# A change to a kernel

A Trainium2 kernel in raw Bass. Each change is traced through the code before it is run; then its result is given, and at the end why.

## The inputs

From the reference program:

~~~python
D_MODEL = 1024
BATCH = 1
SEQ = 256
DEPTH = 1
EPS = 1e-6
ROPE_THETA = 500000.0
Q_BLOCK = 128
MLA_HEADS = 8
MLA_Q_LORA = 256
MLA_KV_LORA = 128
MLA_NOPE = 64
MLA_ROPE = 32
MLA_V = 64
DSA_HEADS = 8
DSA_HEAD_DIM = 64
DSA_ROT = DSA_HEAD_DIM // 4
IDX_HEADS = 8
IDX_DIM = 64
IDX_ROT = IDX_DIM // 4
TOPK_MAX = 256
N_EXPERTS = 32
TOP_K = 4
D_FF = 1024
SWIGLU_LIMIT = 7.0
SWIGLU_ALPHA = 1.702
EXPERT_BLOCK = 256
IN_SPLITS = (MLA_Q_LORA, MLA_KV_LORA, MLA_ROPE,
             DSA_HEADS * DSA_HEAD_DIM, DSA_HEAD_DIM, DSA_HEAD_DIM,
             IDX_HEADS * IDX_DIM, IDX_DIM, IDX_HEADS,
             D_MODEL, D_MODEL)
D_IN = 256 + 128 + 32 + 512 + 64 + 64 + 512 + 64 + 8 + D_MODEL + D_MODEL
kernel_name = 'hybrid_mla_dsa_gated_moe_block'
_drawn_inputs = setup_inputs
def setup_inputs(seed: int = 0) -> dict:
    key = jax.random.key(seed)
    ks = jax.random.split(key, 20)
    f32 = jnp.float32
    L = DEPTH
    def nrm(k, shape, scale):
        return jax.random.normal(k, shape, f32) * scale
    def gain(k, shape):
        return 1.0 + 0.1 * jax.random.normal(k, shape, f32)
    return {
        'x': nrm(ks[0], (BATCH, SEQ, D_MODEL), 1.0),
        'positions': jnp.tile(jnp.arange(SEQ, dtype=jnp.int32)[None, :], (BATCH, 1)),
        'attn_norm_g': gain(ks[1], (L, D_MODEL)),
        'w_in': nrm(ks[2], (L, D_MODEL, D_IN), D_MODEL ** -0.5),
        'mla_q_norm_g': gain(ks[3], (L, MLA_Q_LORA)),
        'mla_w_uq': nrm(ks[4], (L, MLA_Q_LORA, MLA_HEADS * (MLA_NOPE + MLA_ROPE)), MLA_Q_LORA ** -0.5),
        'mla_kv_norm_g': gain(ks[5], (L, MLA_KV_LORA)),
        'mla_w_ukv': nrm(ks[6], (L, MLA_KV_LORA, MLA_HEADS * (MLA_NOPE + MLA_V)), MLA_KV_LORA ** -0.5),
        'w_branch_mla': nrm(ks[7], (L, MLA_HEADS * MLA_V, D_MODEL), (MLA_HEADS * MLA_V) ** -0.5),
        'w_branch_dsa': nrm(ks[8], (L, DSA_HEADS * DSA_HEAD_DIM, D_MODEL), (DSA_HEADS * DSA_HEAD_DIM) ** -0.5),
        'w_out': nrm(ks[9], (L, D_MODEL, D_MODEL), D_MODEL ** -0.5),
        'ffn_norm_g': gain(ks[10], (L, D_MODEL)),
        'router_w': nrm(ks[11], (L, D_MODEL, N_EXPERTS), D_MODEL ** -0.5),
        'router_b': nrm(ks[12], (L, N_EXPERTS), 0.01),
        'w_gate_up': nrm(ks[13], (L, N_EXPERTS, D_MODEL, 2 * D_FF), D_MODEL ** -0.5),
        'b_gate_up': nrm(ks[14], (L, N_EXPERTS, 2 * D_FF), 0.02),
        'w_down': nrm(ks[15], (L, N_EXPERTS, D_FF, D_MODEL), D_FF ** -0.5),
        'b_down': nrm(ks[16], (L, N_EXPERTS, D_MODEL), 0.02),
        'final_norm_g': gain(ks[17], (D_MODEL,)),
    }
def setup_inputs(seed=0):
    import zlib
    import numpy as np
    out = dict(_drawn_inputs(seed))
    spreads = {}
    factors = {'b_gate_up': 5.161, 'b_down': 5.973}
    for name, (base, spread) in spreads.items():
        noise = np.random.default_rng([zlib.crc32(name.encode()), seed]).standard_normal(out[name].shape)
        drawn = base * np.exp(spread * noise) if base else spread * noise
        out[name] = __import__('jax').numpy.asarray(drawn.astype(out[name].dtype))
    for name, factor in factors.items():
        out[name] = (out[name] * factor).astype(out[name].dtype)
    return out
~~~

## The kernel

This version passes the check below. Parts that the changes do not touch are left out, as marked.

~~~python
from contextlib import ExitStack
import numpy as np
import concourse.bass as bass
from concourse import mybir
ALU = mybir.AluOpType
ACT = mybir.ActivationFunctionType
AXX = mybir.AxisListType.X
F32 = mybir.dt.float32
F32R = mybir.dt.float32r
I32 = mybir.dt.int32
P = 128
TOKENS, D = 256, 1024
TT = TOKENS // P
EPS = 1e-6
# ... lines 15 to 20 left out
QK = NOPE + ROPE
HD, ROT = 64, 16
TOPK = min(256, TOKENS // 4)
GATES_AT = Q_LORA + KV_LORA + ROPE + 2 * HEADS * HD + 3 * HD + HEADS
# ... lines 25 to 29 left out
EXPERTS, EXP_K, FF = 32, 4, 1024
# ... lines 31 to 34 left out
KC = D // P
BLK = 512
UNIT = KC * BLK
HALF = BLK // 2
RING = 6
# ... lines 40 to 42 left out
SLOTS_W = 2 * UNITS
HALVED = (0, 1, 4, 5)
PARTS = {7: 2, 8: 2, 9: 4, 10: 4, 11: 4}
ORDER = (6, 7, 1, 8, 2, 3, 4, 9, 10, 5, 0, 11)
Z_UNITS = [[(C_QI, 512)], [(C_KB, 128), (C_KI, HD + HEADS)], [(C_QB, 512)], [(0, C_QB)]]
# ... lines 48 to 52 left out
WARM = (2, 1, 2)
# ... lines 54 to 73 left out
def build(nc, x, positions, attn_norm_g, w_in, mla_q_norm_g, mla_w_uq, mla_kv_norm_g, mla_w_ukv,
# ... lines 75 to 78 left out
    with ctx:
        def sb(name, shape, dt=F32, scope=ctx):
            return scope.enter_context(nc.sbuf_tensor(name, shape, dt))
        def sem(name):
            return ctx.enter_context(nc.semaphore(name))
        cst = sb("cst", [P, KEPT])
        xs = sb("x_res", [P, TT, D])
        bias_gu = sb("bias_gu", [P, EXPERTS, 16])
        stat = sb("stat", [P, 16])
# ... lines 88 to 129 left out
        sq = fb("sq", [P, D])
# ... lines 131 to 155 left out
        raw = sb("raw", [P, SLOTS_W, UNIT])
# ... lines 157 to 166 left out
        B = [ctx.enter_context(nc.psum_tensor(f"bank{i}", [P, BLK], F32)) for i in range(8)]
        ZB, TB, SB, VB = B[0:2], B[2:4], B[4:6], B[6:8]
        TURN = TB + SB
        IDX_BANKS = (SB, TB, SB)
        ACC, GU, PREP, DN = B[0:4], B[4:6], B[6], B[7]
        def const(name, rows=P):
            a = CONST_AT[name]
            if a < KEPT:
                return cst[0:rows, a:a + CONST[name]]
            return cst2[0:rows, a - KEPT:a - KEPT + CONST[name]]
        ident = const("ident")
# ... lines 178 to 189 left out
        raw_in = [sem(f"raw_in{i}") for i in range(SLOTS_W)]
# ... lines 191 to 249 left out
        wo_ps = sem("wo_ps")
        x1_ok = sem("x1_ok")
        f_sq = sem("f_sq")
        f_ms = sem("f_ms")
        f_rt = sem("f_rt")
        x1T_ps = sem("x1T_ps")
        x1T_ok = sem("x1T_ok")
# ... lines 257 to 308 left out
        w_in_v = w_in[0].rearrange("(p c) n -> p c n", c=KC)
        w_uq_v = mla_w_uq[0].rearrange("(p c) n -> p c n", c=2)
        w_ukv_v = mla_w_ukv[0]
        w_br_v = [w[0].rearrange("(c p) n -> p c n", p=P) for w in (w_branch_mla, w_branch_dsa)]
        w_out_v = w_out[0].rearrange("(c p) n -> p c n", p=P)
        w_gu_v = w_gate_up[0].rearrange("e (b p c) n -> e b p (c n)", b=2, c=4)
        w_dn_v = w_down[0].rearrange("e (b p c) n -> e b p (c n)", b=2, c=4)
        def unit(n):
            return front_raw[:, n % RING, :]
        def unit3(n, cols=BLK):
            return unit(n)[:, 0:KC * cols].rearrange("p (c n) -> p c n", c=KC)
        U_UP, U_G, U_BR, U_WO = 4, 5, 9, 11
        up_q = unit(U_UP)[:, 0:2 * HEADS * QK].rearrange("p (c n) -> p c n", c=2)
# ... lines 322 to 329 stand in the diff
            elif n == U_UP:
                eng.wait_ge(up_ps, 4)
            elif n < U_BR:
                eng.wait_ge(g_ps, 4 * (n - U_G + 1))
# ... lines 334 to 343 stand in the diff
            return raw[:, slot, :]
        def landed_part(eng, j, place, c):
            each = 4 // PARTS.get(place, 1)
            if c % each == 0 and c // each < PARTS.get(place, 1) - 1:
                eng.wait_ge(part_in[place][c // each], 16)
            elif c % each == 0:
                landed_expert(eng, j, place)
        def units_through_gate_up(i):
            if isinstance(i, int) and i == 0:
                return GU_UNITS
# ... lines 354 to 356 left out
        mT = hT
        def stepper(eng, signal):
            n = [0]
            def step(ins):
                n[0] += 1
                ins.then_inc(signal, 1)
                eng.wait_ge(signal, n[0])
# ... lines 364 to 366 left out
        def _(sp):
            sp.dma_start(xs[:, 0, :], x[0, 0:P, :]).then_inc(x_in[0], 16)
            def load_front(n):
                if n >= RING:
                    used_up(sp, n - RING)
                done = raw_in[n % RING]
                if n == 0:
                    c0, w = Z_UNITS[0][0]
                    for cs, landed in zip(Z_FIRST, (*z_part, done)):
                        sp.dma_start(unit3(0, w)[:, cs, :], w_in_v[:, cs, c0:c0 + w]).then_inc(landed, 16)
                elif n == 1:
                    at = 0
                    for c0, w in Z_UNITS[1]:
                        sp.dma_start(unit3(1, 200)[:, :, at:at + w], w_in_v[:, :, c0:c0 + w]).then_inc(done, 16)
                        at += w
                elif n < 4:
                    c0, w = Z_UNITS[n][0]
                    sp.dma_start(unit3(n, w), w_in_v[:, :, c0:c0 + w]).then_inc(done, 16)
                elif n == U_UP:
                    sp.dma_start(up_kv, w_ukv_v).then_inc(done, 16)
                    sp.dma_start(up_q, w_uq_v).then_inc(done, 16)
                elif n < U_BR:
                    c0 = GATES_AT + (n - U_G) * BLK
# ... lines 390 to 398 stand in the diff
                sp.dma_start(raw[:, slot, :], w_dn_v[e, u]).then_inc(raw_in[slot], 16)
            load_front(0)
            sp.dma_start(xs[:, 1, :], x[0, P:2 * P, :]).then_inc(x_in[1], 16)
            sp.dma_start(cst[:, P:KEPT], consts[:, P:KEPT]).then_inc(rest_in, 16)
            load_front(1)
            for q in range(4):
                sp.dma_start(bgu[q * EXPERTS:(q + 1) * EXPERTS, :], b_gate_up[0, :, q * BLK:(q + 1) * BLK]).then_inc(small_in, 16)
            sp.dma_start(g_q[:, :], mla_q_norm_g[0].rearrange("(p c) -> p c", c=2)).then_inc(small_in, 16)
            sp.dma_start(g_kv[:, :], mla_kv_norm_g[0].rearrange("(p c) -> p c", c=1)).then_inc(small_in, 16)
# ... lines 408 to 416 left out
            load_gate_up(0, 0, ORDER[0])
            sp.wait_ge(s_mx, 7)
            sp.wait_ge(pv_ps, 6)
            load_gate_up(0, 1, ORDER[1])
            used_up(sp, 7)
            load_gate_up(0, 2, ORDER[2])
            sp.wait_ge(s_mx, 12)
            load_gate_up(0, 3, ORDER[3])
            used_up(sp, 8)
            load_gate_up(1, 0, ORDER[4])
            sp.dma_start(rw[:, :, :], router_w[0].rearrange("(c p) n -> p c n", p=P)).then_inc(router_in, 16)
            for c in range(KC):
                sp.dma_start(g_ffn[:, c:c + 1], ffn_norm_g[0, c * P:(c + 1) * P].rearrange("(p a) -> p a", a=1)).then_inc(router_in, 16)
            used_up(sp, 9)
            load_gate_up(1, 1, ORDER[5])
            used_up(sp, 10)
            load_gate_up(1, 2, ORDER[6])
            load_gate_up(1, 3, ORDER[7])
            sp.wait_ge(br_ok, 2 * KC)
# ... lines 436 to 443 stand in the diff
                snap = (lambda e: e) if opening else sp.snap
                even = snap((2 * j) % EXPERTS)
                odd = snap((2 * j + 1) % EXPERTS)
                even_last = snap((2 * j + (EXPERTS - 1)) % EXPERTS)
                even_next = snap((2 * j + 2) % EXPERTS)
                def load(k, start, e, u):
                    sp.wait_ge(used, SLOTS_W * j + (k + 1 - SLOTS_W))
                    start(e, u, ORDER[k])
                def load_parts(k, src):
                    sp.wait_ge(used, SLOTS_W * j + (k + 1 - SLOTS_W))
                    n = PARTS.get(k, 1)
                    for c in range(n):
                        at = slice(c * UNIT // n, (c + 1) * UNIT // n)
                        done = part_in[k][c] if c < n - 1 else raw_in[ORDER[k]]
                        sp.dma_start(raw[:, ORDER[k], at], src(at)).then_inc(done, 16)
                def load_halves(k, e, u):
                    mid = u % 2 * UNIT + UNIT // 2
                    lead = UNIT // 4 if k == 0 else 0
                    if k == 0:
                        sp.wait_ge(quarter_used, 1)
                        sp.dma_start(raw[:, ORDER[k], 0:lead], w_gu_v[e, u // 2, :, mid - UNIT // 2:mid - UNIT // 2 + lead])\
                            .then_inc(half_in[k], 16)
                    sp.wait_ge(half_used, HALVED.index(k) + 1)
                    sp.dma_start(raw[:, ORDER[k], lead:UNIT // 2], w_gu_v[e, u // 2, :, mid - UNIT // 2 + lead:mid])\
                        .then_inc(half_in[k], 16)
                    sp.wait_ge(used, k + 1)
                    sp.dma_start(raw[:, ORDER[k], UNIT // 2:UNIT], w_gu_v[e, u // 2, :, mid:mid + UNIT // 2])\
                        .then_inc(raw_in[ORDER[k]], 16)
# ... lines 472 to 474 left out
                else:
                    load(0, load_gate_up, even, 2)
                    load(1, load_gate_up, even, 3)
                for u in range(DN_UNITS):
                    load(2 + u, load_down, even_last, u)
                if last:
                    for u in range(GU_UNITS):
                        load_parts(4 + u, lambda at: w_gu_v[odd, u // 2, :, u % 2 * UNIT + at.start:u % 2 * UNIT + at.stop])
                    for u in range(DN_UNITS):
                        load_parts(8 + u, lambda at: w_dn_v[even, u, :, at])
                    for u in range(DN_UNITS):
                        load_parts(10 + u, lambda at: w_dn_v[odd, u, :, at])
                else:
                    for u in range(GU_UNITS):
                        if opening and 4 + u in HALVED:
                            load_halves(4 + u, odd, u)
                        else:
                            load(4 + u, load_gate_up, odd, u)
                    for u in range(DN_UNITS):
                        load(8 + u, load_down, even, u)
                    for u in range(DN_UNITS):
                        load(10 + u, load_gate_up, even_next, u)
# ... lines 497 to 506 left out
            for n in range(2):
                at = slice(n * BLK, (n + 1) * BLK)
                sp.wait_ge(o_ok, n + 1)
                sp.dma_start(out[0, 0:P, at], xs[:, 0, at]).then_inc(out_done, 16)
            sp.wait_ge(o_ok, 3)
            sp.dma_start(out[0, P:2 * P, 0:BLK], xs[:, 1, 0:BLK]).then_inc(out_done, 16)
            sp.wait_ge(out_done, 16 * 2 * TT)
        @block.tensor
        def _(pe):
# ... lines 516 to 519 left out
            def turned(o, src):
                return pe.transpose(o, src, ident)
            def open_clock(n):
                for _ in range(n):
                    pe.matmul(B[6][:, 0:P], work[:, 0, 0:P], work[:, 0, 0:P], start=True, stop=True)
# ... lines 525 to 527 left out
            def turn_x(t):
                pe.wait_ge(x_in[t], 16)
                for c in range(KC):
                    tr = turned(B[2 + 2 * t + c // 4][:, (c % 4) * P:(c % 4 + 1) * P], xs[:, t, c:D:KC])
                    if c % 4 == 3:
                        tr.then_inc(hT_ps, 1)
            def spread_rstd():
                pe.wait_ge(diag_ok, TT)
                pe.wait_ge(rest_in, 16)
                for t in range(TT):
                    mm = pe.matmul(B[6][:, t * P:(t + 1) * P], const("ones"), diag[:, t, :], start=True, stop=True)
                mm.then_inc(rstd_ps, 1)
            z_n = 0
            def z_unit(n):
                nonlocal z_n
                w = sum(c for _, c in Z_UNITS[n])
                for t in range(TT):
# ... lines 545 to 548 left out
                    elif t == 0:
# ... lines 550 to 552 left out
                    for c in range(KC):
# ... lines 554 to 561 left out
                        mm = pe.matmul(ZB[t][:, 0:w], hT[:, c, t * P:(t + 1) * P], unit3(n, w)[:, c, :],
                                       start=c == 0, stop=c == KC - 1)
# ... lines 564 to 572 left out
            def pair_scores(b, banks, signal):
                t = PAIR_BATCHES[b][0]
                w, n = P * (t + 1), len(PAIR_BATCHES[b][1])
                for m in range(n):
                    for k in range(2):
                        h = PAIR_BATCHES[b + k][1][m]
                        rows = slice(HD * k, HD * k + HD)
# ... lines 580 to 594 left out
            def gate_block():
# ... lines 596 to 604 left out
                mm = gemm(ZB[g_n % 2][:, 0:TOKENS], lambda c: unit3(n)[:, c, a:a + P], lambda c: hT[:, c, :], KC)
# ... lines 606 to 611 left out
            for c in range(4):
                tr = turned(B[7][:, c * P:(c + 1) * P], bgu[:, c:BLK:4])
# ... lines 614 to 644 left out
            for t in range(TT):
                at = slice(t * P, (t + 1) * P)
                if t:
                    pe.wait_ge(up_a, 2)
                gemm(SB[0][:, 0:BLK], lambda c: c_qT[:, c, at], lambda c: up_q[:, c, 0:BLK], 2)
                gemm(SB[1][:, 0:256], lambda c: c_qT[:, c, at], lambda c: up_q[:, c, BLK:768], 2).then_inc(up_ps, 1)
# ... lines 651 to 653 left out
                for j in range(2):
                    mm = gemm(VB[j][:, :], lambda c: c_kvT[:, at], lambda c: up_kv[:, j * BLK:(j + 1) * BLK], 1)
# ... lines 656 to 680 left out
            def turn_probs(b):
# ... lines 682 to 684 left out
                for m in range(4):
                    at = (m % 2) * 2 + m // 2 if b >= 8 else m
                    tr = turned(TB[b % 2][:, at * P:(at + 1) * P], prob[:, b % 2, m * P:(m + 1) * P])
# ... lines 688 to 698 left out
            def pair_values(b):
# ... lines 700 to 703 left out
                at = (heads[0] // 2) * P
                for kt in range(t + 1):
                    for k in range(2):
                        mm = pe.matmul(VB[t][V_DIM * k:V_DIM * (k + 1), at:at + n], z_kv[:, kt, HD:2 * HD],
# ... lines 708 to 713 left out
            for b in range(12):
# ... lines 715 to 720 left out
                elif b in (8, 10):
# ... lines 722 to 737 left out
            for mc in range(KC):
                if mc >= 2:
                    pe.wait_ge(br_ok, 2 * (mc - 1) - 1)
                    branch(0, mc)
                branch(1, mc).then_inc(br_ps, 1)
            landed_front(pe, U_WO)
            landed_front(pe, U_WO + 1)
            pe.wait_ge(g_ok, 16)
            pe.wait_ge(pT_ok, 12)
            def project(t, n, chunks=range(KC)):
# ... lines 748 to 759 stand in the diff
            def logits(t, chunks=range(KC)):
                for c in chunks:
                    mm = pe.matmul(B[t][:, 0:EXPERTS], x1T[:, c, t * P:(t + 1) * P], rw[:, c, :], start=c == 0, stop=c == KC - 1)
                if KC - 1 in chunks:
                    mm.then_inc(lg_ps, 1)
            def stay_warm(n):
# ... lines 766 to 792 stand in the diff
                for q, bank in enumerate((PREP, B[0])):
                    for half in range(2):
                        at = half * BLK + q * HALF
                        mm = pe.matmul(bank[half * SLOTS:(half + 1) * SLOTS, 0:HALF], onehot[:, t, :],
                                       xs[:, t, at:at + HALF], start=t == 0, stop=t == TT - 1)
                    if t == TT - 1:
                        mm.then_inc((gath_half, gath_ps)[q], 1)
            pe.wait_ge(hot_first, 1)
            gather_first(0)
            stay_warm(WARM[1])
            ones, before = const("ones"), const("before")
            pe.wait_ge(sel_ok, TT)
            pe.matmul(B[7][:, 0:EXPERTS], ones, sel[:, 0, :], start=True, stop=False)
            pe.matmul(B[7][:, 0:EXPERTS], before, sel[:, 1, :], start=False, stop=True).then_inc(pos_ps, 1)
            for t in range(TT):
                mm = pe.matmul(B[4][:, 0:EXPERTS], ones, sel[:, t, :], start=t == 0, stop=t == TT - 1)
            mm.then_inc(tot_ps, 1)
            def gather():
                for t in range(TT):
                    for half in range(2):
                        mm = pe.matmul(PREP[half * SLOTS:(half + 1) * SLOTS, :], onehot[:, t, :],
                                       xs[:, t, half * BLK:(half + 1) * BLK], start=t == 0, stop=t == TT - 1)
# ... lines 815 to 820 left out
            stay_warm(WARM[2])
# ... lines 822 to 824 left out
            for t in range(TT):
                tr = turned(B[3][:, t * P:(t + 1) * P], gates[:, t, 0:P])
            tr.then_inc(gT_ps, 1)
            pe.wait_ge(gath_ev, 1)
            for c in range(4):
                bank = (PREP, DN)[c // 2]
                tr = turned(bank[:, (c % 2) * P:(c % 2 + 1) * P], ev[:, c:BLK:4])
                if c % 2:
                    tr.then_inc((xT_half_ps, xT_ps)[c // 2], 1)
            def start_sums():
                pe.wait_ge(gT_ok, 1)
                pe.wait_ge(bd_in, 16 * 5)
                for t in range(TT):
                    for n in range(2):
                        rows = slice((2 * t + n) * EXPERTS, (2 * t + n + 1) * EXPERTS)
# ... lines 840 to 847 left out
            def scatter(i):
                pe.wait_ge(sc_ok, i + 1)
                pe.wait_ge(dn_ev, i + 1)
                for t in range(TT):
                    for half in range(2):
                        rows = slice(half * SLOTS, (half + 1) * SLOTS)
# ... lines 854 to 856 left out
            def gate_up(j, odd, u, parted=False):
# ... lines 858 to 862 left out
                elif first and u == 1:
                    pe.wait_ge(xT_ok, 1)
                elif u == 0:
# ... lines 866 to 868 left out
                w = raw[:, ORDER[place % SLOTS_W], :] if parted else landed_expert(pe, j, place)
                last = u == GU_UNITS - 1
                for k in range(2):
                    b, c = u // 2, 2 * (u % 2) + k
                    for pair in range(2):
# ... lines 874 to 877 left out
                        for half in range(2):
                            at = k * 2 * FF + pair * FF + half * BLK
                            mm = pe.matmul(GU[pair][half * SLOTS:(half + 1) * SLOTS, :], xT[:, c, b, :],
                                           w[:, at:at + BLK], start=u == 0 and k == 0, stop=last and k == 1)
# ... lines 882 to 888 left out
            def down(j, odd, u, parted=False, chunks=range(4)):
# ... lines 890 to 894 left out
                w = raw[:, ORDER[place % SLOTS_W], :] if parted else landed_expert(pe, j, place)
                for c in chunks:
                    if parted:
                        landed_part(pe, j, place, c)
                    for half in range(2):
                        at = c * D + half * BLK
                        mm = pe.matmul(DN[half * SLOTS:(half + 1) * SLOTS, :], actT[:, c, u, :], w[:, at:at + BLK],
                                       start=u == 0 and c == 0, stop=u == DN_UNITS - 1 and c == 3)
                if 3 in chunks:
                    mm.then_inc(used, 1)
            def last_down(j, u, chunks):
# ... lines 906 to 908 left out
                w = raw[:, ORDER[place], :]
                for c in chunks:
                    landed_part(pe, j, place, c)
                    for q, bank in enumerate(GU):
                        for half in range(2):
                            at = c * D + half * BLK + q * HALF
                            mm = pe.matmul(bank[half * SLOTS:(half + 1) * SLOTS, 0:HALF], xT[:, c, u, :], w[:, at:at + HALF],
# ... lines 916 to 920 left out
            def last_scatter(i):
                pe.wait_ge(sc_ok, i + 1)
                for q in range(2):
                    pe.wait_ge(dn_ev, i + (q + 1))
                    for t in range(TT):
                        for half in range(2):
                            rows = slice(half * SLOTS, (half + 1) * SLOTS)
                            mm = pe.matmul(ACC[2 * t + half][:, q * HALF:(q + 1) * HALF], scat[rows, t * P:(t + 1) * P],
                                           ev[rows, q * HALF:(q + 1) * HALF], start=False, stop=True, skip_group_check=True)
# ... lines 930 to 998 left out
        def _(act):
            step = stepper(act, act_step)
            act.dma_start(cst[:, 0:P], consts[:, 0:P]).then_inc(cst_in, 16)
            act.dma_start(g_in[:, :], attn_norm_g[0].rearrange("(p c) -> p c", c=KC)).then_inc(g_in_in, 16)
            act.wait_ge(one_ok, 1)
            step(act.activation(stat[:, 15:16], stat[:, 14:15], ACT.Sqrt))
            for t in range(TT):
                act.wait_ge(x_in[t], 16)
                step(act.activation(sgT[:, 0:2, :, :].rearrange("p c a t -> p (c a t)"),
                                    xs[:, t, :], ACT.Square, accum_out=stat[:, t:t + 1]))
                act.copy(stat[:, 6:7], stat[:, t:t + 1]).then_inc(x_sq, 1)
# ... lines 1010 to 1015 left out
                act.activation(stat[:, 4 + t:5 + t], stat[:, 2 + t:3 + t], ACT.Sqrt).then_inc(x_rt, 1)
            z_out = [lambda t: z_qi[:, t, :], lambda t: z_kv[:, t, :], lambda t: z_qb[:, t, :], lambda t: z_ml[:, t, :]]
            def z_evac(n):
                w = sum(c for _, c in Z_UNITS[n])
                for t in range(TT):
# ... lines 1021 to 1023 left out
                    act.activation(z_out[n](t), ZB[t][:, 0:w], ACT.Copy, scale=stat[:, t:t + 1]).then_inc(z_ok, 1)
# ... lines 1025 to 1036 left out
            def gate_evac():
                nonlocal g_n
                act.wait_ge(g_ps, g_n + 1)
                act.copy(sgT[:, g_n % KC, g_n // KC, :], ZB[g_n % 2][:, 0:TOKENS]).then_inc(g_ok, 1)
                g_n += 1
            for b in range(6):
# ... lines 1043 to 1045 left out
                act.activation(prob[:, b % 2, :], IDX_BANKS[b // 2][b % 2][:, :], ACT.Relu, scale=HD ** -0.5).then_inc(idx_rl, 1)
# ... lines 1047 to 1053 left out
            for t in range(TT):
                step(act.activation(probT[:, 0, 0:Q_LORA], z_ml[:, t, 0:Q_LORA],
                                    ACT.Square, accum_out=stat[:, 7 + t:8 + t]))
                step(act.activation(probT[:, 0, 0:KV_LORA], z_ml[:, t, Q_LORA:Q_LORA + KV_LORA],
                                    ACT.Square, accum_out=stat[:, 9 + t:10 + t]))
            act.copy(stat[:, 6:7], stat[:, 10:11]).then_inc(c_sq, 1)
            act.wait_ge(c_ms, 1)
            act.activation(stat[:, 7:11], stat[:, 7:11], ACT.Sqrt).then_inc(c_rt, 1)
# ... lines 1062 to 1065 left out
            for t in range(TT):
                act.wait_ge(up_ps, 2 * t + 1)
                q_flat = q_ml[:, t, :, :].rearrange("p h d -> p (h d)")
                act.activation(q_flat[:, 0:BLK], SB[0][:, :], ACT.Copy, scale=stat[:, 11 + t:12 + t]).then_inc(up_a, 1)
                act.activation(q_flat[:, BLK:768], SB[1][:, 0:256], ACT.Copy, scale=stat[:, 11 + t:12 + t]).then_inc(up_a, 1)
                act.wait_ge(up_ps, 2 * t + 2)
                for j in range(2):
                    src = VB[j][:, :].rearrange("p (h d) -> p h d", h=4)
                    act.activation(k_ml[:, t, 4 * j:4 * j + 4, 0:NOPE], src[:, :, 0:NOPE], ACT.Copy,
                                   scale=stat[:, 13 + t:14 + t]).then_inc(up_a, 1)
# ... lines 1076 to 1080 left out
            def exps(b):
# ... lines 1082 to 1084 left out
                for m in range(len(heads)):
                    ex = act.activation(prob[:, b % 2, m * w:(m + 1) * w], prob[:, b % 2, m * w:(m + 1) * w], ACT.Exp,
                                        bias=mx[:, b % 2, m:m + 1], accum_out=den[:, b % 2, m:m + 1])
                ex.then_inc(p_ex, 1)
            def out_of(b):
                if b % 6 in (1, 5):
                    act.wait_ge(pv_ps, b + 1)
                    t = BATCHES[b % 6][0]
                    to = mlaT if b < 6 else dsaT
                    act.copy(to[:, :, t * P:(t + 1) * P], VB[t][:, :].rearrange("p (j q) -> p j q", j=4)).then_inc(pv_ok, 1)
# ... lines 1095 to 1102 left out
                if b in GATES_ATT and b not in GATES_FIRST:
                    gate_evac()
                act.wait_ge(pT_ps, b + 1)
                act.copy(probT[:, b % 2, :], TB[b % 2][:, :]).then_inc(pT_ok, 1)
            out_of(11)
            for mc in range(0, KC, 2):
                act.wait_ge(sg_ok, KC + mc + 2)
                act.activation(sgT[:, mc:mc + 2, :, :], sgT[:, mc:mc + 2, :, :], ACT.Sigmoid).then_inc(sig_ok, 1)
            def x1T_out(j, t, c0, n, bank):
                act.wait_ge(x1T_ps, j)
# ... lines 1113 to 1134 stand in the diff
            def tokens_out(i):
                act.wait_ge(gath_ps, i + 1)
                act.copy(ev[:, :], PREP[:, :]).then_inc(gath_ev, 1)
            act.wait_ge(gath_half, 1)
            act.copy(ev[:, 0:HALF], PREP[:, 0:HALF])
            act.wait_ge(gath_ps, 1)
            act.copy(ev[:, HALF:BLK], B[0][:, 0:HALF]).then_inc(gath_ev, 1)
            act.wait_ge(gT_ps, 1)
            act.copy(gateT[:, 0:TOKENS], B[3][:, 0:TOKENS]).then_inc(gT_ok, 1)
            act.wait_ge(n_ok, 1)
# ... lines 1145 to 1153 left out
            def sigmoid(i):
                act.wait_ge(glu_ok, i + 1)
                act.activation(sig, glu, ACT.Sigmoid, scale=ALPHA).then_inc(sig2_ok, 1)
# ... lines 1157 to 1177 left out
            step(act.activation(stat[:, 15:16], const("ones")[:, 0:1], ACT.Sqrt))
            scatter_out(items - 1)
            act.wait_ge(half_ps, 1)
            act.copy(ev[:, 0:HALF], GU[0][:, 0:HALF]).then_inc(dn_ev, 1)
            act.wait_ge(used, UNITS * items)
            act.copy(ev[:, HALF:BLK], GU[1][:, 0:HALF]).then_inc(dn_ev, 1)
            def squared(t, n):
                act.activation(raw[:, ORDER[10 + n], t * BLK:(t + 1) * BLK], ACC[2 * t + n][:, :], ACT.Square,
                               scale=D ** -0.5, accum_out=stat[:, 7 + 2 * t + n:8 + 2 * t + n]).then_inc(y_sq, 1)
            def y_root(t, n):
                act.wait_ge(y_half, t + 1)
                act.wait_ge(y_sq, 2 * t + 2)
                act.activation(stat[:, 4 + t:5 + t], stat[:, 7 + 2 * t + n:8 + 2 * t + n], ACT.Sqrt,
                               bias=stat[:, 2 + t:3 + t]).then_inc(y_rt, 1)
# ... lines 1192 to 1202 left out
            act.activation(xs[:, 1, BLK:D], xs[:, 1, BLK:D], ACT.Copy, scale=stat[:, 1:2]).then_inc(o_act, 1)
            act.wait_ge(o_act, 1)
            act.dma_start(out[0, P:2 * P, BLK:D], xs[:, 1, BLK:D]).then_inc(out_done, 16)
        @block.vector
        def _(dve):
            step = stepper(dve, dve_step)
            def rotate(view, heads, half, every):
# ... lines 1210 to 1219 left out
                return dve.tensor_tensor(view, ta, tb, ALU.add)
            dve.memset(work[:, 0, 0:P], 0.0).then_inc(warm_ok, 1)
            dve.memset(stat[:, 14:15], 1.0).then_inc(one_ok, 1)
            dve.wait_ge(g_in_in, 16)
            def hidden(t):
                for k in range(2):
                    dve.wait_ge(hT_ps, 2 * t + k + 1)
                    dve.tensor_tensor(hT[:, 4 * k:4 * k + 4, t * P:(t + 1) * P], B[2 + 2 * t + k][:, :].rearrange("p (c n) -> p c n", c=4),
                                      g_in[:, 4 * k:4 * k + 4].unsqueeze(2).to_broadcast([P, 4, P]), ALU.mult).then_inc(hT_ok, 1)
            def x_rstd(t):
                dve.wait_ge(x_sq, t + 1)
                dve.tensor_scalar(stat[:, 2 + t:3 + t], stat[:, t:t + 1], 1.0 / D, EPS, ALU.mult, ALU.add).then_inc(x_ms, 1)
                dve.wait_ge(x_rt, t + 1)
                dve.reciprocal(stat[:, t:t + 1], stat[:, 4 + t:5 + t]).then_inc(x_rs, 1)
                dve.wait_ge(x_rs, t + 1)
                dve.tensor_scalar(diag[:, t, :], ident, stat[:, t:t + 1], None, ALU.mult).then_inc(diag_ok, 1)
# ... lines 1236 to 1242 left out
            for t in range(TT):
                dve.tensor_scalar(ang[:, 1, t, :], const("invfreq"), pos_f[:, t:t + 1], None, ALU.mult)
                last = dve.tensor_scalar(ang[:, 0, t, :], const("invfreq"), pos_f[:, t:t + 1], None, ALU.mult)
# ... lines 1246 to 1248 left out
            step(dve.tensor_scalar(turns[:, 0], ang[:, 0], 1.0 / (2 * np.pi), 0.25, ALU.mult, ALU.add))
            step(dve.tensor_scalar(turns[:], turns[:], magic, None, ALU.add))
            step(dve.tensor_scalar(turns[:], turns[:], magic, None, ALU.subtract))
            rest = 2 * np.pi
            for _ in range(3):
                part = float((np.float32(rest).view(np.uint32) & np.uint32(0xFFFFF000)).view(np.float32))
                rest -= part
                step(dve.scalar_tensor_tensor(out=ang[:], in0=turns[:], scalar=-part, in1=ang[:], op0=ALU.mult, op1=ALU.add))
            step(dve.tensor_scalar(ang[:, 0], ang[:, 0], float(np.pi / 2), None, ALU.add))
# ... lines 1258 to 1260 left out
            dve.tensor_copy(rstd_row, B[6][:, 0:TOKENS]).then_inc(row_ok, 1)
# ... lines 1262 to 1270 left out
            for pair in range(2):
                dve.tensor_copy(bias_gu[:, :, 8 * pair:8 * pair + 8].rearrange("p e (c h) -> p e c h", h=2),
                                B[7][:, :].rearrange("p (c r h e) -> p r e c h", r=2, h=2, e=EXPERTS)[:, pair]).then_inc(bgu_ok, 1)
            dve.wait_ge(small_in, SMALL)
            for b in range(6):
# ... lines 1276 to 1278 left out
                for m, h in enumerate(heads):
# ... lines 1280 to 1282 left out
                    else:
                        ins = dve.scalar_tensor_tensor(out=score[:, t, 0:w], in0=src, scalar=w_idx[:, t, h:h + 1],
                                                       in1=score[:, t, 0:w], op0=ALU.mult, op1=ALU.add)
# ... lines 1286 to 1289 left out
            for t in range(TT):
                last = dve.tensor_tensor(score[:, t, t * P:(t + 1) * P], score[:, t, t * P:(t + 1) * P], const("causal"), ALU.add)
            step(last)
            def topk():
                for t in range(TT):
# ... lines 1295 to 1304 left out
                    dve.tensor_scalar(over, sc, thr, 0.0, ALU.is_gt, ALU.add, accum_out=cnt[:, t:t + 1])
                    step(dve.tensor_scalar(same, sc, thr, None, ALU.is_equal))
                    dve.tensor_tensor_scan(count, same, same, 0.0, ALU.add, ALU.max)
                    if t:
                        yield
                    step(dve.tensor_scalar(cnt[:, t:t + 1], cnt[:, t:t + 1], -1.0, float(TOPK), ALU.mult, ALU.add))
                    step(dve.scalar_tensor_tensor(out=same, in0=count, scalar=cnt[:, t:t + 1], in1=same, op0=ALU.is_le, op1=ALU.mult))
                    step(dve.tensor_tensor(over, over, same, ALU.add))
                    step(dve.tensor_scalar(allow[:, t, 0:w], over, -1.0, -NEG, ALU.add, ALU.mult))
                    step(dve.tensor_tensor(allow[:, t, t * P:(t + 1) * P], allow[:, t, t * P:(t + 1) * P], const("causal"), ALU.add))
                    yield
            dve.wait_ge(c_sq, 1)
            step(dve.tensor_scalar(stat[:, 7:9], stat[:, 7:9], 1.0 / Q_LORA, EPS, ALU.mult, ALU.add))
            dve.tensor_scalar(stat[:, 9:11], stat[:, 9:11], 1.0 / KV_LORA, EPS, ALU.mult, ALU.add).then_inc(c_ms, 1)
# ... lines 1319 to 1325 left out
            dve.reciprocal(stat[:, 11:15], stat[:, 7:11]).then_inc(c_rs, 1)
# ... lines 1327 to 1330 left out
            for t in range(TT):
                dve.wait_ge(up_ps, 2 * t + 2)
                dve.wait_ge(up_a, 4 * t + 4)
                for j in range(2):
                    src = VB[j][:, :].rearrange("p (h d) -> p h d", h=4)
                    dve.tensor_scalar(v_ml[:, t, 4 * j:4 * j + 4, :], src[:, :, NOPE:NOPE + V_DIM],
                                      stat[:, 13 + t:14 + t], None, ALU.mult).then_inc(up_d, 1)
# ... lines 1338 to 1341 left out
            def masked(b):
                t, heads = (BATCHES + PAIR_BATCHES)[b]
                w, n = P * (t + 1), len(heads)
                scale = (QK if b < 6 else HD) ** -0.5
# ... lines 1346 to 1350 left out
                if b >= 6:
                    mask = allow[:, t, 0:w].unsqueeze(1).to_broadcast([P, n, w])
                    step(dve.scalar_tensor_tensor(out=pr, in0=src, scalar=scale, in1=mask, op0=ALU.mult, op1=ALU.add))
                else:
                    if t:
                        dve.tensor_scalar(pr[:, :, 0:P], src[:, :, 0:P], scale, None, ALU.mult)
                    mask = const("causal").unsqueeze(1).to_broadcast([P, n, P])
                    step(dve.scalar_tensor_tensor(out=pr[:, :, t * P:w], in0=src[:, :, t * P:w], scalar=scale, in1=mask,
                                                  op0=ALU.mult, op1=ALU.add))
# ... lines 1360 to 1374 left out
                    masked(b + 1)
                normalised(b)
                next(parts, None)
            for mc in range(KC):
                dve.wait_ge(br_ps, mc + 1)
                dve.wait_ge(sig_ok, mc // 2 + 1)
                sg = sgT[:, mc, :, :].rearrange("p a t -> p (a t)")
                dve.tensor_tensor(sg, sg, SB[mc % 2][:, :], ALU.mult).then_inc(br_ok, 1)
                dve.wait_ge(br_ok, 2 * mc + 1)
                dve.tensor_tensor(mT[:, mc, :], sg[:, 0:TOKENS], sg[:, TOKENS:2 * TOKENS], ALU.add).then_inc(br_ok, 1)
# ... lines 1385 to 1398 stand in the diff
            def route(t):
                dve.wait_ge(lg_ps, t + 1)
                step(dve.scalar_tensor_tensor(out=lg[:, t, :], in0=B[t][:, 0:EXPERTS],
                                              scalar=stat[:, t:t + 1], in1=rb[:, :], op0=ALU.mult, op1=ALU.add))
                step(dve.max(top8[:, t, :], lg[:, t, :]))
                step(dve.memset(top8[:, t, EXP_K:8], ABSENT))
# ... lines 1405 to 1420 stand in the diff
                return dve.tensor_scalar(onehot[:, t, :], const("slot")[:, 0:SLOTS], posc[:, t, bass.ds(i, 1)],
                                         stat[:, t:t + 1], ALU.is_equal, ALU.mult)
            def pick_tokens(i):
                for t in range(TT):
                    hot = pick_tile(i, t)
                hot.then_inc(hot_ok, 1)
            def first_tokens(t, counts, picked):
                dve.wait_ge(pos_ps, t + 1)
                step(dve.scalar_tensor_tensor(out=pm[:, t, :], in0=counts[:, 0:EXPERTS], scalar=1.0, in1=sel[:, t, :],
                                              op0=ALU.add, op1=ALU.mult))
                step(positions_of(0, slice(t, t + 1)))
                pick_tile(0, t).then_inc(picked, 1)
            root(1)
            first_tokens(0, B[4], hot_first)
            route(1)
            first_tokens(1, B[7], hot_ok)
            def weigh_tokens(i):
                for t in range(TT):
                    gd = dve.tensor_scalar(gated[:, t, :], const("slot"), posc[:, t, bass.ds(i, 1)],
# ... lines 1440 to 1443 left out
            step(dve.tensor_reduce(r_s[:, :, 2:3], r_b[:, :, :], AXX, ALU.add))
# ... lines 1445 to 1451 left out
            step(dve.tensor_reduce(r_s[:, 0, 0:1], B[4][:, 0:EXPERTS], AXX, ALU.max))
            dve.wait_ge(bd_in, 16 * 5)
            for k, (bank, done, ok) in enumerate(((PREP, xT_half_ps, xT_half), (DN, xT_ps, xT_ok))):
                dve.wait_ge(done, 1)
                dve.tensor_tensor(xT[:, 2 * k:2 * k + 2, :, :], bank[:, 0:HALF].rearrange("p (c h s) -> p c h s", c=2, h=2),
# ... lines 1457 to 1464 left out
            step(dve.tensor_reduce(r_s[:, 0, 0:1], r_s[:, 0, 1:4], AXX, ALU.add))
            dve.tensor_scalar(n_items[:, 0:1], r_s[:, 0, 0:1], float(EXPERTS - 2), None, ALU.add)
            dve.tensor_scalar(n_items[:, 1:2], r_s[:, 0, 0:1], 0.5, float(EXPERTS // 2 - 2), ALU.mult, ALU.add).then_inc(n_ok, 1)
# ... lines 1468 to 1477 left out
            def activate(i, last=False):
                e = i % EXPERTS if isinstance(i, int) else dve.snap(i % EXPERTS)
                def add_bias(pair):
                    dve.wait_ge(turn_ps, 2 * i + (pair + 1))
                    dve.tensor_tensor(gub[:, pair, :].rearrange("p (j s) -> p j s", s=SLOTS),
                                      GU[pair][:, :].rearrange("p (j s) -> p j s", s=SLOTS),
                                      bias_gu[:, bass.ds(e, 1), 8 * pair:8 * pair + 8].rearrange("p a j -> p (a j)")
                                      .unsqueeze(2).to_broadcast([P, 8, SLOTS]), ALU.add).then_inc(bias_ok, 1)
# ... lines 1486 to 1502 left out
                dve.scalar_tensor_tensor(out=lin, in0=lin, scalar=1.0, in1=glu, op0=ALU.add, op1=ALU.mult).then_inc(prod_ok, 1)
# ... lines 1504 to 1518 left out
            for t in range(TT):
                for n in range(2):
                    at = slice(n * BLK, (n + 1) * BLK)
                    dve.tensor_tensor(ACC[2 * t + n][:, :], ACC[2 * t + n][:, :], xs[:, t, at], ALU.add).then_inc(x1_in, 1)
# ... lines 1523 to 1538 left out
            def with_gain(t, n):
                at = slice(n * BLK, (n + 1) * BLK)
                dve.tensor_tensor(xs[:, t, at], ACC[2 * t + n][:, :], final_g[:, at], ALU.mult).then_inc(yg_ok, 1)
            def first_half(t, n):
                dve.wait_ge(y_sq, 2 * t + 1)
                dve.tensor_scalar(stat[:, 2 + t:3 + t], stat[:, 7 + 2 * t + n:8 + 2 * t + n], EPS, None, ALU.add).then_inc(y_half, 1)
            def inverse(t):
                dve.wait_ge(y_rt, t + 1)
                dve.reciprocal(stat[:, t:t + 1], stat[:, 4 + t:5 + t]).then_inc(fin_r, 1)
# ... lines 1548 to 1553 left out
            def weighted(n):
                at = slice(n * BLK, (n + 1) * BLK)
                dve.scalar_tensor_tensor(out=xs[:, 0, at], in0=ACC[n][:, :], scalar=stat[:, 0:1], in1=final_g[:, at],
# ... lines 1557 to 1562 left out
            dve.tensor_scalar(xs[:, 1, 0:BLK], xs[:, 1, 0:BLK], stat[:, 1:2], None, ALU.mult).then_inc(o_ok, 1)
# ... lines 1564 to 1617 left out
~~~

## The check

Each version is built for the chip and then run in the instruction-level simulator with its race detector on. The run must end, and the outputs must be finite and agree with the reference within bounds. A version can fail by a data race, a semaphore race, a deadlock, NaN or inf, wrong values, a read of memory that it has not written, or a refusal by the build. The simulator fills memory that was never written with NaN and refuses most reads of bytes that still belong to an earlier tile.

## Change 1, to the kernel above

~~~diff
--- before.py
+++ after.py
@@ -322,8 +322,10 @@
         up_kv = unit(U_UP)[:, 2 * HEADS * QK:2 * HEADS * QK + HEADS * (NOPE + V_DIM)]
         br_w = [unit(U_BR + i)[:, 0:4 * D].rearrange("p (c n) -> p c n", c=4) for i in range(2)]
         EXTRA = [16 if s in (1, U_UP % RING) else 0 for s in range(RING)]
+        LAST_OUT = (U_WO + 1) % RING
+        last_out = unit(U_WO + 1).rearrange("p (q c n) -> p q c n", q=2, c=KC)
         def landed_front(eng, n):
-            eng.wait_ge(raw_in[n % RING], 16 * (n // RING + 1) + EXTRA[n % RING])
+            eng.wait_ge(raw_in[n % RING], 16 * (n // RING + (2 if n == U_WO + 1 else 1)) + EXTRA[n % RING])
         def used_up(eng, n):
             if n < U_UP:
                 eng.wait_ge(z_ps, 2 * n + 2)
@@ -334,10 +336,10 @@
             elif n < U_WO:
                 eng.wait_ge(br_ps, KC)
             else:
-                eng.wait_ge(wo_ps, 3 + n - U_WO)
+                eng.wait_ge(wo_ps, 2 if n == U_WO else 5)
         FRONT_LOADS = [len([n for n in range(FRONT_UNITS) if n % RING == s]) for s in range(SLOTS_W)]
         def arrived(slot):
-            return 16 * FRONT_LOADS[slot] + (EXTRA[slot] if slot < RING else 0)
+            return 16 * (FRONT_LOADS[slot] + (2 if slot == LAST_OUT else 0)) + (EXTRA[slot] if slot < RING else 0)
         def landed_expert(eng, j, place):
             slot = ORDER[place % SLOTS_W]
             eng.wait_ge(raw_in[slot], 16 * j + (16 * (place // SLOTS_W + 1) + arrived(slot)))
@@ -390,9 +392,11 @@
                     sp.dma_start(unit3(n), w_in_v[:, :, c0:c0 + BLK]).then_inc(done, 16)
                 elif n < U_WO:
                     sp.dma_start(br_w[n - U_BR], w_br_v[n - U_BR]).then_inc(done, 16)
+                elif n == U_WO:
+                    sp.dma_start(unit3(n), w_out_v[:, :, 0:BLK]).then_inc(done, 16)
                 else:
-                    c0 = (n - U_WO) * BLK
-                    sp.dma_start(unit3(n), w_out_v[:, :, c0:c0 + BLK]).then_inc(done, 16)
+                    for q in range(2):
+                        sp.dma_start(last_out[:, q], w_out_v[:, :, BLK + q * HALF:BLK + (q + 1) * HALF]).then_inc(done, 16)
             def load_gate_up(e, u, slot):
                 sp.dma_start(raw[:, slot, :], w_gu_v[e, u // 2, :, u % 2 * UNIT:(u % 2 + 1) * UNIT]).then_inc(raw_in[slot], 16)
             def load_down(e, u, slot):
@@ -436,8 +440,10 @@
             load_down(0, 0, ORDER[8])
             used_up(sp, 11)
             load_down(0, 1, ORDER[9])
-            used_up(sp, 12)
-            load_gate_up(2, 0, ORDER[10])
+            for q in range(2):
+                sp.wait_ge(wo_ps, 4 + q)
+                at = slice(q * UNIT // 2, (q + 1) * UNIT // 2)
+                sp.dma_start(raw[:, ORDER[10], at], w_gu_v[2, 0, :, at]).then_inc(raw_in[ORDER[10]], 16)
             sp.wait_ge(lg_ps, 2)
             load_gate_up(2, 1, ORDER[11])
             def load_round(j, last, opening=False):
@@ -748,12 +754,18 @@
                 for c in chunks:
                     if t == 0 and n == 0:
                         pe.wait_ge(br_ok, 2 * (c + 1))
-                    mm = pe.matmul(B[2 * t + n][:, :], mT[:, c, t * P:(t + 1) * P], unit3(U_WO + n)[:, c, :],
+                    w = unit3(U_WO)[:, c, :] if n == 0 else last_out[:, :, c, :]
+                    mm = pe.matmul(B[2 * t + n][:, :], mT[:, c, t * P:(t + 1) * P], w, start=c == 0, stop=c == KC - 1)
+                if KC - 1 in chunks:
+                    mm.then_inc(wo_ps, 1)
+            def project_last(q, chunks=range(KC)):
+                for c in chunks:
+                    mm = pe.matmul(B[3][:, q * HALF:(q + 1) * HALF], mT[:, c, P:2 * P], last_out[:, q, c, :],
                                    start=c == 0, stop=c == KC - 1)
                 if KC - 1 in chunks:
                     mm.then_inc(wo_ps, 1)
-            def turn_x1(t, chunks, bank):
-                pe.wait_ge(x1_ok, 2 * t + chunks[0] // 4 + 1)
+            def turn_x1(t, chunks, bank, ready):
+                pe.wait_ge(x1_ok, ready)
                 for k, c in enumerate(chunks):
                     tr = turned(bank[:, k * P:(k + 1) * P], xs[:, t, c * P:(c + 1) * P])
                 tr.then_inc(x1T_ps, 1)
@@ -766,27 +778,30 @@
                 for _ in range(n):
                     pe.matmul(B[2][:, 0:P], const("ones"), ident, start=True, stop=True)
             project(0, 0)
-            project(0, 1)
-            project(1, 0, range(4))
-            turn_x1(0, range(4), B[4])
-            turn_x1(0, range(4, 8), B[5])
-            project(1, 0, range(4, 8))
-            project(1, 1, range(4))
-            turn_x1(1, range(4), B[6])
-            pe.wait_ge(x1T_ok, 2)
+            project(1, 0)
+            project(0, 1, range(4))
+            turn_x1(0, range(4), B[4], 1)
+            turn_x1(1, range(4), B[6], 2)
+            project(0, 1, range(4, 8))
+            project_last(0, range(4))
+            turn_x1(0, range(4, 8), B[5], 3)
+            pe.wait_ge(x1T_ok, 1)
             pe.wait_ge(rw_ok, 1)
-            logits(0)
-            project(1, 1, range(4, 8))
+            logits(0, range(4))
+            project_last(0, range(4, 8))
             pe.wait_ge(x1T_ok, 3)
+            logits(0, range(4, 8))
+            project_last(1, range(4))
+            turn_x1(1, range(4, 6), B[7], 4)
+            project_last(1, range(4, 8))
             logits(1, range(4))
             pe.wait_ge(cst2_in, 16)
             pe.wait_ge(sel_ok, 1)
             pe.matmul(B[4][:, 0:EXPERTS], const("before"), sel[:, 0, :], start=True, stop=True).then_inc(pos_ps, 1)
-            turn_x1(1, range(4, 6), B[7])
-            turn_x1(1, range(6, 8), B[5])
-            stay_warm(WARM[0])
+            turn_x1(1, range(6, 8), B[5], 5)
             pe.wait_ge(x1T_last, 1)
             logits(1, range(4, 6))
+            stay_warm(WARM[0])
             pe.wait_ge(x1T_ok, 4)
             logits(1, range(6, 8))
             def gather_first(t):
@@ -1113,22 +1128,27 @@
                 act.copy(x1T[:, c0:c0 + n, t * P:(t + 1) * P], bank[:, 0:n * P].rearrange("p (c t) -> p c t", c=n)).then_inc(x1T_ok, 1)
             def x1_root(t):
                 act.wait_ge(f_ms, t + 1)
-                act.activation(stat[:, 4 + t:5 + t], stat[:, 2 + t:3 + t], ACT.Sqrt).then_inc(f_rt, 1)
-            def x1_square(t, n):
-                act.wait_ge(x1_ok, 2 * t + n + 1)
-                at = slice(n * BLK, (n + 1) * BLK)
-                act.activation(sq[:, at], xs[:, t, at], ACT.Square, scale=D ** -0.5,
-                               accum_out=stat[:, 7 + 2 * t + n:8 + 2 * t + n]).then_inc(f_sq, 1)
-            x1_square(0, 0)
-            x1_square(0, 1)
+                act.wait_ge(f_sq, (3, 5)[t])
+                act.activation(stat[:, 4 + t:5 + t], stat[:, (8, 11)[t]:(9, 12)[t]], ACT.Sqrt, bias=stat[:, 2 + t:3 + t]).then_inc(f_rt, 1)
+            def x1_square(t, n, ready, to, start=None, width=BLK):
+                act.wait_ge(x1_ok, ready)
+                at = slice(n * BLK, n * BLK + width) if start is None else slice(start, start + width)
+                dump = (0, BLK, 0, BLK, BLK + HALF)[ready - 1]
+                if ready > 2:
+                    act.wait_ge(f_sq, min(ready - 2, 2))
+                act.activation(sq[:, dump:dump + width], xs[:, t, at], ACT.Square, scale=D ** -0.5,
+                               accum_out=stat[:, to:to + 1]).then_inc(f_sq, 1)
+            x1_square(0, 0, 1, 7)
+            x1_square(1, 0, 2, 9)
             x1T_out(1, 0, 0, 4, B[4])
-            x1T_out(2, 0, 4, 4, B[5])
+            x1T_out(2, 1, 0, 4, B[6])
+            x1_square(0, 1, 3, 8)
+            x1T_out(3, 0, 4, 4, B[5])
             x1_root(0)
-            x1_square(1, 0)
-            x1T_out(3, 1, 0, 4, B[6])
-            x1_square(1, 1)
+            x1_square(1, 1, 4, 10, BLK, HALF)
+            x1_square(1, 1, 5, 11, BLK + HALF, HALF)
+            x1_root(1)
             x1T_out(5, 1, 6, 2, B[5])
-            x1_root(1)
             for t in range(TT):
                 act.wait_ge(lg_mx, t + 1)
                 act.activation(r_b[:, t, :], lg[:, t, :], ACT.Exp, bias=r_s[:, t, 0:1]).then_inc(lg_ex, 1)
@@ -1385,14 +1405,9 @@
             dve.wait_ge(router_in, 16 * (KC + 1))
             dve.tensor_tensor(rw[:, :, :], rw[:, :, :], g_ffn[:, :].unsqueeze(2).to_broadcast([P, KC, EXPERTS]),
                               ALU.mult).then_inc(rw_ok, 1)
-            def residual(t, n):
-                dve.wait_ge(wo_ps, 2 * t + n + 1)
-                at = slice(n * BLK, (n + 1) * BLK)
-                dve.tensor_tensor(xs[:, t, at], xs[:, t, at], B[2 * t + n][:, :], ALU.add).then_inc(x1_ok, 1)
-            def mean(t):
-                dve.wait_ge(f_sq, 2 * t + 2)
-                dve.tensor_scalar(stat[:, 2 + t:3 + t], stat[:, 7 + 2 * t:8 + 2 * t], stat[:, 8 + 2 * t:9 + 2 * t], EPS,
-                                  ALU.add, ALU.add).then_inc(f_ms, 1)
+            def residual(t, at, done, bank):
+                dve.wait_ge(wo_ps, done)
+                dve.tensor_tensor(xs[:, t, at], xs[:, t, at], bank, ALU.add).then_inc(x1_ok, 1)
             def root(t):
                 dve.wait_ge(f_rt, t + 1)
                 step(dve.reciprocal(stat[:, t:t + 1], stat[:, 4 + t:5 + t]))
@@ -1405,16 +1420,19 @@
                 dve.tensor_scalar(r_s[:, t, 0:1], top8[:, t, 0:1], -1.0, None, ALU.mult).then_inc(lg_mx, 1)
                 step(dve.match_replace(r_a[:, t, :], top8[:, t, :], lg[:, t, :], REMOVED))
                 dve.tensor_scalar(sel[:, t, :], r_a[:, t, :], REMOVED, None, ALU.is_equal).then_inc(sel_ok, 1)
-            residual(0, 0)
-            residual(0, 1)
-            mean(0)
+            residual(0, slice(0, BLK), 1, B[0][:, :])
+            residual(1, slice(0, BLK), 2, B[2][:, :])
+            dve.wait_ge(f_sq, 1)
+            dve.tensor_scalar(stat[:, 2:3], stat[:, 7:8], EPS, None, ALU.add).then_inc(f_ms, 1)
+            residual(0, slice(BLK, D), 3, B[1][:, :])
             root(0)
-            residual(1, 0)
+            residual(1, slice(BLK, BLK + HALF), 4, B[3][:, 0:HALF])
             route(0)
-            residual(1, 1)
             dve.wait_ge(x1T_ps, 4)
             dve.tensor_copy(x1T[:, 4:6, P:2 * P], B[7][:, 0:2 * P].rearrange("p (c t) -> p c t", c=2)).then_inc(x1T_last, 1)
-            mean(1)
+            dve.wait_ge(f_sq, 4)
+            dve.tensor_scalar(stat[:, 3:4], stat[:, 9:10], stat[:, 10:11], EPS, ALU.add, ALU.add).then_inc(f_ms, 1)
+            residual(1, slice(BLK + HALF, D), 5, B[3][:, HALF:BLK])
             def positions_of(c, ts=slice(0, TT)):
                 return dve.tensor_scalar(posc[:, ts, c * EXPERTS:(c + 1) * EXPERTS], pm[:, ts, :], -1.0 - SLOTS * c, None, ALU.add)
             def pick_tile(i, t):
~~~

### Trace

1. The hunks, in order.
 - Front helpers: `LAST_OUT`, the view `last_out`, `landed_front`, `used_up`, `arrived`; semaphores `raw_in[0]` and `wo_ps`.
 - `load_front`: unit 12 arrives as two DMAs of [P, 8, 256].
 - SP preload into `ORDER[10]` (slot 0): two halves, gated by `wo_ps` 4 and 5.
 - PE `project`, `project_last` (banks B[0] to B[3], semaphore `wo_ps`) and `turn_x1`.
 - PE schedule: order of projections, transposes into B[4] to B[7], logits into B[0] and B[1].
 - ACT: `x1_root` with a bias, `x1_square` with new stat columns and dump places; `f_sq` now counts to 5.
 - DVE: `residual` takes a slice and a bank; `mean` becomes two inline sums.

2. Counts on `raw_in[0]`. Unit 12 lies in slot 12 % 6 = 0. Units 0 and 6 leave 16 + 16, and unit 12 adds 32, giving 64. `landed_front(pe, U_WO + 1)` waits for 16 * (2 + 2) = 64. Only the full total is waited for, so the two DMAs sharing the semaphore cannot satisfy it early. For the experts, `arrived(0)` is 16 * (3 + 2) = 80, and place 10 waits for 16 + 80 = 96. The actual total is 64 + 32 = 96. Later rounds add 16 each. The counts agree.

3. Slot reuse. `wo_ps` is incremented as 1 project(0,0), 2 project(1,0), 3 project(0,1), 4 project_last(0), 5 project_last(1). Unit 11's last reader is project(1,0), so `used_up(sp, 11)` waiting for 2 suffices. Half q=0 of `last_out` is elements 0 to 2047 of the slot, read by project(0,1) and project_last(0), complete at 4. Half q=1 is 2048 to 4095, complete at 5. `at` is exactly 0:2048, then 2048:4096. The SP gates close this.

4. Operand shape. `last_out[:, :, c, :]` is [P, 2, 256] with steps 2048 and 1, a moving operand of 512 elements into B[1][:, :]. The partition comes from dim 0 and the later steps stay in the row, as the hardware wants. Whether the builder insists on identical free shapes is not shown; the element counts match.

5. PE dependencies. `turn_x1` signals `x1T_ps` in the order B[4], B[6], B[5], B[7], B[5]; ACT copies for 1, 2, 3, 5 and DVE for 4. logits(0, 0:4) waits for `x1T_ok` 1, and logits(0, 4:8) waits for 3. logits(1, 0:4) reads the copy of B[6], covered by that same 3. The rewrite of B[5] is after that wait too. B[0] is overwritten by logits(0) only after `x1_ok` 1, and B[1] by logits(1) only after `x1_ok` 3, both reached through the copies. These close.

6. Bank B[3]. Both parts of the last projection use it: `pe.matmul(B[3][:, q * HALF:(q + 1) * HALF], ...)`. Group q=0 ends before group q=1 starts, so q=1's `start` clearing the bank's bits leaves q=0's sums intact. The values are right.
 But who reads in between? DVE runs `residual(1, slice(BLK, BLK + HALF), 4, B[3][:, 0:HALF])` after `wo_ps` 4. What keeps PE out of B[3] during that read? PE's stream after the fourth increment is `pe.wait_ge(x1T_ok, 3)`, then logits(0, 4:8), then `project_last(1, range(4))`, which writes B[3][:, 256:512] on all 128 partitions.

7. Testing for a hidden order. `x1T_ok` 3 comes from `x1T_out(3, 0, 4, 4, B[5])`, which depends on the third transpose and `x1_ok` 3. It says nothing of `x1_ok` 4. DVE's fourth residual stands behind `root(0)`, which needs `f_rt` 1 from `x1_root(0)`, an instruction ACT issues after that very `x1T_out(3)`. So the wait PE passes is satisfied before DVE can begin the read. `logits` as printed contains no wait. The first PE wait for `x1_ok` 4 is in `turn_x1(1, range(4, 6), B[7], 4)`, after the four matmuls of q=1 have been issued.

8. Does overlap follow? After `x1T_ok` 3, PE has four narrow logits matmuls of 32 columns and then enters B[3] for 256-column matmuls. DVE must wait through an ACT square root and a reciprocal, then reads B[3] for 256 columns. Nothing orders these two, and the likely timing puts the read inside the q=1 matmuls. The columns are disjoint, but the Trainium skill on PSUM states that TensorE writing and VectorE reading one bank and 32-partition quadrant together raise a collision even at disjoint columns; bank sharing is to be guarded by bank and quadrant, not address. The opposite order, with DVE finished first, is not enforced either.

9. The other halved outputs in the printed code use different banks per half: `gather_first` uses PREP and B[0], and `last_down` uses GU[0] and GU[1]. There the early reader has a bank to itself; B[3] here does not.

10. ACT statistics. Squares fill stat 7 (t0 first), 9 (t1 first), 8 (t0 second), 10 and 11 (t1 quarters), with `f_sq` 1 to 5. DVE forms stat 2 = stat 7 + EPS after `f_sq` 1, and stat 3 = stat 9 + stat 10 + EPS after 4. `x1_root(0)` takes sqrt(stat 8 + stat 2) after `f_sq` 3; `x1_root(1)` takes sqrt(stat 11 + stat 3) after 5. Sums are complete and EPS is counted once each.
 Dump places 0, 512, 0, 512, 768: the third waits for `f_sq` 1, the fourth and fifth for 2. No dump overwrites an unfinished one.

11. Deadlock. DVE's fourth residual needs `f_rt` 1, which needs `f_sq` 3 and `x1_ok` 3, all earlier. The fifth needs `f_sq` 4 and `wo_ps` 5; PE reaches 5 after `turn_x1(1, 4:6)`, which needs only `x1_ok` 4. `sel_ok` 1 comes from route(0), fed by `lg_ps` 1, already issued. ACT's fifth square needs residual 5, and x1T_out(5) follows once PE passes `sel_ok`. Within the printed lines no cycle appears.

12. Weighing. The semaphore counts, slot halves, statistics and wait graph hold. The fault is PE's q=1 accumulation into B[3] with no order against DVE's read of B[3]'s first half. It is a PSUM bank conflict present on the expected schedule, reached well before any output. The remaining doubt is whether the detector judges PSUM by bank or only by bytes. The forecast is a data race on bank 3.

Verdict before the run: it fails with a data race (chance of passing: 10 in 100).

### Result

The version failed with a data race.

~~~text
PsumBankConflict: PSUM bank conflict (core 0): DVE READ(bank3) and the earlier PE WRITE(bank3) both use PSUM bank 3, partitions 0-31, and nothing orders them: the earlier instruction is PE instruction #541 and engine DVE is only synchronized with PE instructions through #533.
Prior Instruction I-1160 :  PE Matmult out=[dt.float32@bank3_set+256:[[512, 128], [1, 256]]] in=[dt.float32@front_raw_set+2816:[[24576, 128], [1, 256]], dt.float32@hT_set+896:[[2048, 128], [1, 128]]] start_tensor_calc=False stop_tensor_calc=False tile_size=(128, 128) tile_position=(0, 0) 
Current Instruction I-2668 : DVE TensorTensor wait:S[wo_ps]>=4 out=[dt.float32@x_res_set+1536:[[2048, 128], [1, 256]]] in=[dt.float32@x_res_set+1536:[[2048, 128], [1, 256]], dt.float32@bank3_set:[[512, 128], [1, 256]]] op=AluOpType.add  update:S[x1_ok]++1
~~~

## Trying a fix

Steps 6 to 8 found this. DVE's READ(bank3) is the fourth `residual`, waiting for `wo_ps` 4 (PE #533). Four logits later, PE #538 to #541 are `project_last(1, range(4))`; front_raw_set+2816 is q 1, c 3. The quarter needs its own bank: B[2] is idle after `x1_ok` 2.

~~~diff
--- before.py
+++ after.py
@@ -761,5 +761,5 @@
             def project_last(q, chunks=range(KC)):
                 for c in chunks:
-                    mm = pe.matmul(B[3][:, q * HALF:(q + 1) * HALF], mT[:, c, P:2 * P], last_out[:, q, c, :],
+                    mm = pe.matmul(B[3 - q][:, 0:HALF], mT[:, c, P:2 * P], last_out[:, q, c, :],
                                    start=c == 0, stop=c == KC - 1)
                 if KC - 1 in chunks:
@@ -1433,5 +1433,5 @@
             dve.wait_ge(f_sq, 4)
             dve.tensor_scalar(stat[:, 3:4], stat[:, 9:10], stat[:, 10:11], EPS, ALU.add, ALU.add).then_inc(f_ms, 1)
-            residual(1, slice(BLK + HALF, D), 5, B[3][:, HALF:BLK])
+            residual(1, slice(BLK + HALF, D), 5, B[2][:, 0:HALF])
             def positions_of(c, ts=slice(0, TT)):
                 return dve.tensor_scalar(posc[:, ts, c * EXPERTS:(c + 1) * EXPERTS], pm[:, ts, :], -1.0 - SLOTS * c, None, ALU.add)
~~~

PE writes B[2] for q 1 only after waiting for `x1_ok` 3, so the second residual has read that bank. `stay_warm` rewrites B[2] only after `turn_x1` has waited for `x1_ok` 5, which follows the fifth residual's read. B[3] gets no second group. Every count, and every wait, stays as it was, so no new cycle arises. The remaining risk is a second fault in the reordered statistics or in left-out lines. Chance of passing: 88 in 100.

The patched version passed the check.

The pass confirms that moving the q=1 quarter to B[2] ends the conflict in the simulator; the patched version was not run on a chip. It cures the fault: reader and writer now use different banks, with no wait added. The overlap of the early residual with the last projection is kept, and nothing of the change is given up. The printed code shows no other place that has to be mended.

## Why change 1 failed

The deciding rule comes from the message and the Trainium skill on PSUM: a TensorE write and a VectorE read are kept apart by bank and quadrant, not by columns. Before the change the whole of B[3] was projected before any residual read it, which protected the bank. The skill reports error 1004 and mostly wrong reads for such an overlap, so a chip run that overlaps is harmed (not run).

The trace in hindsight. The forecast was right, and by the real cause. Step 9 is false: "The other halved outputs in the printed code use different banks per half". `last_scatter` writes both `q` halves into the same bank, `ACC[2 * t + half][:, q * HALF:(q + 1) * HALF]`; the waits of that bank's readers are left out, so the print does not show whether any reads it between the halves. The result settles step 12's doubt: the detector judges by bank and partitions, since the two accesses use disjoint columns. The doubt in step 4 about the two-run operand is settled for the build and simulator by the patched version, which keeps `last_out[:, :, c, :]`.

To carry over. When an accumulation is split so that a VectorE or ScalarE read of the first part can start early, check that no TensorE matmul of the next part writes the same PSUM bank and quadrant while nothing orders it after that read, even at other columns.
